# A change to a kernel

A Trainium2 kernel in raw Bass. Each change is traced through the code before it is run; then its result is given, and at the end why.

## The inputs

From the reference program:

~~~python
D_MODEL = 2048
BATCH = 1
SEQ = 256
DEPTH = 2
D_MIX = D_MODEL
HEAD_DIM = 128
N_HEADS_A = 8
N_HEADS_B = 8
D_A = N_HEADS_A * HEAD_DIM
D_B = N_HEADS_B * HEAD_DIM
IDX_HEADS = 16
IDX_DIM = 64
TOPK_MAX = 256
Q_BLOCK = 128
RET_CHUNK = 128
N_BUCKETS = 32
MAX_EXACT = 16
MAX_DISTANCE = 128
ROPE_BASE = 10000.0
EPS = 1e-6
IN_SIZES = (D_A, HEAD_DIM, HEAD_DIM, D_A, IDX_HEADS * IDX_DIM, IDX_DIM, IDX_HEADS, D_B, D_B, D_B, D_B)
N_IN = 2 * D_A + 2 * HEAD_DIM + IDX_HEADS * IDX_DIM + IDX_DIM + IDX_HEADS + 4 * D_B
DEPTH_2 = 1
PLE_DIM = 256
D_CONV = D_MODEL // 2
CONV_K = 3
D_REC = D_MODEL // 2
HG_HEAD_DIM = 128
HG_HEADS = D_REC // HG_HEAD_DIM
HG_VDIM = D_REC // HG_HEADS
CHUNK = 64
LB_FLOOR = 1e-30
IN_SPLITS = [D_CONV, D_CONV, D_CONV, D_CONV,
             D_REC, D_REC, D_REC, D_REC,
             D_MODEL, D_MODEL]
IN_COLS = sum(IN_SPLITS)
_drawn_inputs = setup_inputs
def setup_inputs(seed=0):
    out = dict(first_inputs(seed))
    for name, value in second_inputs(seed + 1).items():
        if name != "x":
            out[name + "_2"] = value
    return out
def setup_inputs(seed=0):
    import zlib
    import numpy as np
    out = dict(_drawn_inputs(seed))
    spreads = {}
    factors = {'q_norm_gain': 8.0,
     'k_norm_gain': 8.0,
     'ret_norm_gain': 4.968,
     'norm_mix_g_2': 4.236,
     'hg_norm_g_2': 64.0,
     'ple_norm_g_2': 64.0,
     'final_norm_g_2': 7.743,
     'p_2': 8.0,
     'w_ple_gate_2': 8.0,
     'w_ple_proj_2': 8.0}
    for name, (base, spread) in spreads.items():
        noise = np.random.default_rng([zlib.crc32(name.encode()), seed]).standard_normal(out[name].shape)
        drawn = base * np.exp(spread * noise) if base else spread * noise
        out[name] = __import__('jax').numpy.asarray(drawn.astype(out[name].dtype))
    for name, factor in factors.items():
        out[name] = (out[name] * factor).astype(out[name].dtype)
    return out
~~~

## The kernel

This version passes the check below. Parts that the changes do not touch are left out, as marked.

~~~python
from contextlib import ExitStack, contextmanager
import math
import numpy as np
import concourse.bass as bass
from concourse import mybir
F32 = mybir.dt.float32
F32R = mybir.dt.float32r
BF16 = mybir.dt.bfloat16
I32 = mybir.dt.int32
U8 = mybir.dt.uint8
ALU = mybir.AluOpType
ACT = mybir.ActivationFunctionType
AX = mybir.AxisListType.X
ds = bass.ds
P = 128
D = 2048
S = 256
M = S // P
KT = D // P
DEPTH = 2
HD = 128
NH = 8
# ... lines 23 to 45 left out
C_ID = 0
# ... lines 47 to 55 left out
V1 = {"b_mod": (0, 96), "norm_gain": (96, 32)}
V2, _at = {}, 0
for _n, _k in (("c", 16), ("norm_mix_g_2", 16), ("hg_norm_g_2", 8), ("ple_norm_g_2", 16), ("conv_w_2", 24),
               ("lb_param_2", 8), ("ret_norm_gain", 16), ("q_norm_gain", 2), ("k_norm_gain", 2)):
    V2[_n] = (_at, _k)
    _at += _k
NV2 = _at
LEVELS = 7
KPG = P // NB
# ... lines 65 to 76 stand in the diff
    k[:, C_ID:C_ID + P] = np.eye(P)
    r = np.arange(P)
    k[:, C_MASK:C_MASK + P] = (r[None, :] >= r[:, None])
    k[:, C_MASK + P:C_MASK + 2 * P] = 1.0
    half = HD // 2
    k[:, C_INV:C_INV + half] = np.float32(10000.0) ** (-np.arange(half, dtype=np.float32) / np.float32(half))
    lg = np.log1p(-np.exp2(-5.0 - np.arange(NH)))
    for m in range(M):
# ... lines 85 to 98 left out
class Seen:
    def __init__(self, eng, sem, start=0):
        self.eng, self.sem, self.n, self.i, self.per, self.base = eng, sem, start, None, 0, 0
    def next(self, more=1):
        self.n += more
        return self.n + self.base if self.i is None else self.i * self.per + (self.base + self.n)
    def skip(self, n):
        self.n += n
    def ahead(self, n):
        v = self.next(n)
        self.n -= n
        return v
# ... lines 111 to 121 left out
def build(nc, x, c, positions, rel_bias, norm_gain, w_mod, b_mod, w_in, q_norm_gain, k_norm_gain, ret_norm_gain,
# ... lines 123 to 125 left out
    with ctx:
        def sb(name, shape, dt=F32):
            return ctx.enter_context(nc.sbuf_tensor(name, shape, dt))
        def sem(name):
            return ctx.enter_context(nc.semaphore(name))
        xres = sb("xres", [P, M, D])
        ht_hi = sb("ht_hi", [P, KT, S], F32R)
        ht_lo = sb("ht_lo", [P, KT, S], F32R)
        proj = sb("proj", [P, M, 8192])
        raw = sb("raw", [P, RAW, 4, CH])
        w_hi = sb("w_hi", [P, SPL, 2, CH], F32R)
        w_lo = sb("w_lo", [P, SPL, 2, CH], F32R)
# ... lines 138 to 142 left out
        acol = sb("acol", [P, DEPTH * KT])
# ... lines 144 to 152 left out
        ident = kst[:, C_ID:C_ID + P]
# ... lines 154 to 157 left out
        macc = scr[:, 3072:5120].rearrange("p (b e n) -> p b e n", b=2, e=2)
        macc_h = proj[:, :, 6144:7168].rearrange("p e (b n) -> p b e n", b=2)
        xs = proj[:, :, 0:D]
# ... lines 161 to 174 left out
        def xt(k, n=1):
            return proj[:, k // 8, D + k % 8 * S:D + (k % 8 + n) * S]
# ... lines 177 to 180 left out
        def v2(n, i=0, k=1):
            return vcol[:, P + V2[n][0] + i:P + V2[n][0] + i + k]
# ... lines 183 to 210 left out
        def level_views(dst, src, levels_of=range(LEVELS)):
            for n in levels_of:
                h = 64 >> n
                dv, sv = (a.rearrange("p (n two t) -> p n two t", two=2, t=h) for a in (dst[:, n, :], src))
                yield (n, (dv[:, :, 0, :], sv[:, :, 0, :]), (dv[:, :, 1, :], sv[:, :, 1, :]),
                       sv[:, :, 0, h - 1:h].broadcast_to([P, S // (2 * h), h]))
        def of_layer(l):
            return lambda k: (one(acol, l * KT + k), one(modc, l * 48 + k))
        def of_outputs(l):
            return lambda k: None if k < NH else v2("ret_norm_gain", l * NH + k - NH)
        def gains(name):
            return lambda k: v2(name, k)
        acc = ctx.enter_context(nc.psum_tensor("acc", [P, 2, M, CH], F32))
        tps = ctx.enter_context(nc.psum_tensor("tps", [P, 2, CH], F32))
        sps = ctx.enter_context(nc.psum_tensor("sps", [P, 2, CH], F32))
        key_cols, bias_cols = sps[:, 0, :], sps[:, 1, :]
        gates = nc.dram_tensor("gates", (DEPTH * KT, P), F32, kind="Internal").ap()
        embedded = nc.dram_tensor("embedded", (S, D), F32, kind="Internal").ap()
        p_in = proj[:, :, 2304:2560]
        pt_hi, pt_lo = ht_hi[:, 4:6, :], ht_lo[:, 4:6, :]
# ... lines 231 to 242 left out
        raw_landed = [sem(f"raw_landed{j}") for j in range(RAW)]
        hi_ready = sem("hi_ready")
        raw_read = sem("raw_read")
        split_used = sem("split_used")
        acc_taken = sem("acc_taken")
# ... lines 248 to 252 left out
        mod_summed = sem("mod_summed")
# ... lines 254 to 258 left out
        gate_out = sem("gate_out")
        gate_bc = sem("gate_bc")
        s_levels = sem("s_levels")
        rb_zeroed = sem("rb_zeroed")
        buckets_ready = sem("buckets_ready")
        pick_ready = sem("pick_ready")
        xs_ready = sem("xs_ready")
        xt_turned = sem("xt_turned")
# ... lines 267 to 272 stand in the diff
        onehot_used = sem("onehot_used")
        bias_ready = sem("bias_ready")
        rot_ready = sem("rot_ready")
        sums_ready = sem("sums_ready")
        squares_ready = sem("squares_ready")
        row_summed = sem("row_summed")
        root_ready = sem("root_ready")
        rstd_ready = sem("rstd_ready")
        turn_in = sem("turn_in")
        turned = sem("turned")
        turn_hi = sem("turn_hi")
        turn_lo = sem("turn_lo")
# ... lines 285 to 379 left out
        def landed_start(t):
            return sum(32 if j % 10 < 8 else 16 for j in range(t % RAW, t + 1, RAW))
# ... lines 382 to 389 left out
        def slots_of_chunks():
            plan, item, piece = [{}, {}], 0, 4 * 8
            for l in range(DEPTH):
                for k in range(0 if l else 2, NCH + 5):
                    rows, mods = [], {}
                    for j in range(4):
                        rows.append(item % RAW)
                        item += 1
                        if 2 * j + 1 in PIECES[l].get(k, ()):
                            mods[2 * j + 1] = piece // 4, piece % 4, item % RAW
                            item, piece = item + 1, piece + 1
                    plan[l][k] = rows, mods
                assert item % RAW == 0 and piece % 4 == 0
            return plan
        PLAN = slots_of_chunks()
        SUM_AT, TAKE_AT = {}, {}
        for l in range(DEPTH):
            for k in range(0 if l else 2, NCH + 5):
                for x, (n, q, slot) in PLAN[l][k][1].items():
                    if q == 3:
                        SUM_AT[n], TAKE_AT[n] = (l, k, 7), (l, k + 1, 3)
                        if 8 <= k < 11:
                            at = k if x == 1 else k + 1
# ... lines 413 to 420 stand in the diff
        def home(n):
            if 12 <= n < 16 or n == 23:
                return macc_h[:, (n + n // 23) % 2, :, :]
            return macc[:, n % 2, :, :]
        block = ctx.enter_context(nc.Block())
        @block.sync
        def _(sp):
            free = Seen(sp, raw_read)
# ... lines 429 to 440 left out
            def pieces(src, col, n, width=CH, kts=4):
                for j in range(RAW):
                    sp.wait_ge(raw_read, free.next(2))
                    sp.dma_start(raw[:, j, 0:kts, 0:width], src(j, col, width)).then_inc(raw_landed[j], 16)
            def land(slot, src, width=CH):
                sp.wait_ge(raw_read, free.next(2))
                sp.dma_start(raw[:, slot, :, 0:width], src).then_inc(raw_landed[slot], 16)
            for i in range(4):
                for j in range(8):
                    slot = (10 * i + j) % RAW
                    sp.wait_ge(raw_read, free.next(2))
                    for b in range(2):
                        sp.dma_start(raw[:, slot, :, :].rearrange("p (k a) n -> p k a n", a=2)[:, :, b, :],
                                     wm[0][:, 2 * j:2 * j + 2, b * D + i * CH:b * D + (i + 1) * CH])\
                          .then_inc(raw_landed[slot], 16)
                for g in range(2):
                    land((10 * i + 8 + g) % RAW, full(wi[0])(i, CHUNKS[g] * CH, CH))
            for l in range(DEPTH):
                for k, g in enumerate(CHUNKS + [NCH] + [0, 1, 2, 3]):
# ... lines 460 to 463 left out
                    for j in range(4):
                        land(rows[j], w(j, g * CH, width), width)
                        if 2 * j + 1 in mods:
                            n, q, slot = mods[2 * j + 1]
                            land(slot, full(wm[n // 12])(q, n % 12 * CH, CH))
                if l == 0:
                    for j in range(RAW):
                        sp.wait_ge(raw_read, free.next(2))
                        sp.dma_start(raw[:, j, 0:2, :], wp2[:, :, j * CH:(j + 1) * CH]).then_inc(raw_landed[j], 16)
# ... lines 473 to 489 left out
        def _(pe):
            pe.sem_inc(split_used, SPL)
            pe.sem_inc(turned, 2)
            pe.sem_inc(mod_summed, 2)
            pe.sem_inc(qn_turned, 2)
            pe.sem_inc(hg_turned, 1)
            pe.sem_inc(cv_turned, 2)
            lo = Seen(pe, raw_read, 8)
            taken = Seen(pe, acc_taken)
            t_in, t_lo = Seen(pe, turn_in), Seen(pe, turn_lo)
            def layer_pair(p):
# ... lines 501 to 504 left out
                for e in range(2):
                    for m in range(M):
                        o, col = e * S + m * P, (2 * p + e) * P
                        tr = pe.transpose(tps[:, p % 2, o:o + P], xl[:, m, col:col + P], ident)
                    tr.then_inc(turned, 1)
            def layer_ready(x):
                if x < 6:
                    layer_pair(x + 2)
                if x < 8:
                    t_lo.skip(2)
                    pe.wait_ge(turn_lo, t_lo.ahead(2))
            def gemm(turns, halves, group, width=CH, side=None, side_per=None, at=None,
# ... lines 517 to 519 left out
                def last_by_rows(n):
                    buf = (n // group + base) % 2
                    for m in range(M):
                        for x, (slot, kts) in enumerate(halves[n:]):
                            if m == 0:
                                pe.wait_ge(raw_read, lo.next(reads))
                            for u, kt in enumerate(kts):
                                hi_m, lo_m = (a[:, kt, m * P:(m + 1) * P] for a in (ht_hi, ht_lo))
# ... lines 528 to 530 left out
                                mm = pe.matmul(o, lo_m, w_hi[:, slot, u, 0:width], start=False,
# ... lines 532 to 536 left out
                def body(t, first):
                    for x, (slot, kts) in enumerate(halves):
# ... lines 539 to 545 left out
                        if x % group == 0:
                            pe.wait_ge(acc_taken, taken.next())
                        pe.wait_ge(raw_read, lo.next(reads))
                        for u, kt in enumerate(kts):
                            for m in range(M):
                                hi_m, lo_m = (a[:, kt, m * P:(m + 1) * P] for a in (ht_hi, ht_lo))
# ... lines 552 to 555 left out
                                mm = pe.matmul(o, lo_m, w_hi[:, slot, u, 0:width], start=False, stop=stop)
                        mm.then_inc(split_used, 1)
                        if at:
# ... lines 559 to 561 left out
                            if (l, k, x % 8) in SUMS:
                                n = SUMS[l, k, x % 8]
                                if 8 <= k < 12:
                                    pe.wait_ge(qt_ready, qtr.ahead(2))
                                if k == 12:
                                    pe.wait_ge(rqt_ready, rq.ahead(2))
# ... lines 568 to 583 left out
            def early_pair(p, source, wait):
                if p == 0:
                    early[0] = t_lo.n
                wait(p)
                for e in range(2):
                    pe.wait_ge(turn_lo, t_lo.ahead(0))
                    for m in range(M):
                        o = e * S + m * P
                        tr = pe.transpose(tps[:, p % 2, o:o + P], source(2 * p + e, m), ident)
                tr.then_inc(turned, 2)
                t_lo.skip(2)
# ... lines 595 to 604 left out
            def early_ready(x):
                if x < 8:
                    pe.wait_ge(turn_lo, early[0] + 2 * x + 4)
# ... lines 608 to 611 left out
            pe.transpose(tps[:, 0, 0:P], vcol[:, 0:P], ident)
            pe.transpose(tps[:, 0, P:P + NV2], xn[0:NV2, 0, 0, :], ident[0:NV2, 0:NV2]).then_inc(vec_turned, 1)
            m_taken = Seen(pe, mod_taken)
            m_ready = Seen(pe, mod_ready)
            def mod_sums(src, parts=1):
# ... lines 617 to 619 left out
                for j in range(4):
                    for e in range(parts):
                        mm = pe.matmul(tps[:, 1, j:j + 1], src[:, e, j * P:(j + 1) * P], ones,
                                       start=e == 0, stop=e == parts - 1)
                mm.then_inc(mod_summed, 1)
            def spread_keys(n):
# ... lines 626 to 629 left out
                for e in range(CH // w):
                    at = P * (g0 + e)
                    mm = pe.matmul(key_cols[:, e * w:(e + 1) * w], key_pick[:, at:at + P], b_t, start=True, stop=True)
                mm.then_inc(keys_spread, 1)
            def look_up(n):
# ... lines 635 to 638 left out
                for e in range(CH // w):
                    for m in range(w // P):
                        c = (n % 4 * (CH // w) + e) * KPG * NH + m * S
                        mm = pe.matmul(bias_cols[:, c:c + KPG * NH], onehot[:, n % 2, e * w + m * P:e * w + (m + 1) * P],
                                       rb_diag, start=True, stop=True)
                mm.then_inc(onehot_used, 1)
# ... lines 645 to 648 left out
            def steps(n, count):
                for j in range(n, n + count):
                    if j < 23:
                        spread_keys(j + 1)
                    look_up(j)
            def pair_sums():
                pe.wait_ge(mod_taken, m_taken.next())
                m_taken.skip(1)
                pe.wait_ge(mod_ready, m_ready.next())
                for b in range(2):
                    for j in range(4):
# ... lines 660 to 705 stand in the diff
            qn, qtr, prb, ptr, yr = (Seen(pe, s) for s in (qn_ready, qt_ready, probs_ready, pt_ready, y_ready))
            rq, rs, rt = (Seen(pe, s) for s in (rqt_ready, rst_ready, ret_taken))
            rd = Seen(pe, rot_done, 2)
            kr, gt = Seen(pe, k_ready), Seen(pe, gate_rows)
            def index_queries(g):
                for b in range(2):
                    for m in range(M):
                        o = QI + (2 * g + b) * P
                        tr = pe.transpose(tps[:, 0, b * S + m * P:b * S + (m + 1) * P], proj[:, m, o:o + P], ident)
                tr.then_inc(qi_turned, 1)
# ... lines 716 to 722 left out
            def index_start(t, x, first):
                if x == 12:
                    pe.wait_ge(acc_taken, taken.ahead(1))
                    pe.wait_ge(k_ready, kr.next())
                    for m in range(M):
                        tr = pe.transpose(tps[:, 0, m * P:(m + 1) * P], xn[:, 0, m, :], ident)
                    tr.then_inc(k_turned, 1)
# ... lines 730 to 740 left out
            def gate_columns(l):
                pe.wait_ge(mod_taken, 1 + 12 * (l + 1))
                pe.transpose(tps[0:KT, 0, 0:P], modc[:, l * 48 + 32:l * 48 + 48], ident).then_inc(gate_turned, 1)
            def gate_and_keys(l, x):
                if x == 4 and l == 0:
                    gate_columns(l)
                if x == 10:
# ... lines 748 to 750 left out
                    for m in range(M):
                        tr = pe.transpose(tps[:, 0, S + m * P:S + (m + 1) * P], xn[:, 1, m, :], ident)
                    tr.then_inc(k_turned, 1)
            def heads(t, x, first):
                if first and x == 0:
                    pe.wait_ge(kt_ready, ktt.next())
                    pe.wait_ge(mod_taken, m_taken.ahead(1))
                if x % 8 == 5:
                    pe.wait_ge(mod_taken, m_taken.ahead(1))
# ... lines 760 to 763 left out
                for b in range(2):
                    if x % 8 == 0:
                        pe.wait_ge(qn_ready, qn.next())
                        for m in range(M):
                            tr = pe.transpose(tps[:, b, m * P:(m + 1) * P], xn[:, b, m, :], ident)
                        tr.then_inc(qn_turned, 1)
# ... lines 770 to 775 left out
                    if x % 8 == 5:
                        pe.wait_ge(probs_ready, prb.next())
                        for n in range(3):
                            tr = pe.transpose(tps[:, b, n * P:(n + 1) * P], lg[:, b, n * P:(n + 1) * P], ident)
                        tr.then_inc(probs_turned, 1)
# ... lines 781 to 787 left out
            def retention(l, u):
                p, n = u // 4, u % 4
                if 4 <= u <= 16 and n == 0:
                    for b in range(2):
                        h = 2 * (p - 1) + b
                        pe.wait_ge(rst_ready, rs.next())
                        pe.wait_ge(acc_taken, 2 + LAYER * l + (12 if p <= 2 else 13))
# ... lines 795 to 799 left out
                if u < 16 and n == 0:
                    pe.wait_ge(mod_taken, m_taken.ahead(1))
                for b in range(2):
                    h = 2 * p + b
                    if u < 16 and n == 0:
                        pe.wait_ge(rot_done, rd.next())
                        for w, col in enumerate((QB, KB)):
                            for m in range(M):
                                tr = pe.transpose(tps[:, b, w * S + m * P:w * S + (m + 1) * P],
                                                  proj[:, m, col + h * HD:col + (h + 1) * HD], ident)
                        tr.then_inc(rqk_turned, 1)
                    if u < 16 and n == 2:
                        if p == 0:
                            pe.wait_ge(y_ready, yr.ahead(2))
# ... lines 814 to 834 left out
            def embedding_turned(t, x, first):
                if x == 11:
                    pe.wait_ge(p_landed, 16)
                    for k in range(2):
                        for m in range(M):
                            o = k * S + m * P
                            tr = pe.transpose(tps[:, 0, o:o + P], p_in[:, m, k * P:(k + 1) * P], ident)
# ... lines 842 to 899 left out
            def hgrn(t, x, first):
                g, n, c = 2 * t + x // 8, x % 8, x // 8
                begin = first and x < 8
                if n == 1:
                    pe.wait_ge(hg_in, hin.next())
                    for b in range(2):
                        for m in range(M):
                            tr = pe.transpose(tps[:, 0, b * S + m * P:b * S + (m + 1) * P], xn[:, b, m, :], ident)
# ... lines 908 to 919 left out
            def conv_turn(b, u=True, gate=True):
                pe.wait_ge(cv_in, cin.next())
                pe.wait_ge(cv_y, cy.next())
                for m in range(M):
                    if u:
                        tr = pe.transpose(tps[:, b, m * P:(m + 1) * P], xn[:, b, m, :], ident)
                    if gate:
                        tr = pe.transpose(tps[:, b, S + m * P:S + (m + 1) * P], lgc[:, b, m, :], ident)
# ... lines 928 to 931 left out
            def conv_second(t, x, first):
                if x in (2, 3, 5, 6):
                    conv_turn((2, 3, 5, 6).index(x) % 2, gate=False)
                if 10 <= x < 14:
                    if x == 10:
                        pe.wait_ge(hg_y, 1 + NH)
                    for b in range(2):
# ... lines 939 to 941 left out
                        for m in range(M):
                            tr = pe.transpose(tps[:, b, m * P:(m + 1) * P], proj[:, m, col:col + P], ident)
# ... lines 944 to 979 left out
        def _(act):
# ... lines 981 to 991 left out
            slot_free = Seen(act, split_used)
# ... lines 993 to 999 left out
            def split(turns, nh, group, width=CH, halves=2, evac=None, side=None, side_per=None, at=None,
# ... lines 1001 to 1007 left out
                def body(t, first):
                    for x in range(nh):
# ... lines 1010 to 1027 left out
                        if first and prior and x == 3:
                            last, n = prior
                            act.wait_ge(split_used, results.next(8))
# ... lines 1031 to 1043 left out
            def turn_tile(k, scale):
                act.wait_ge(turned, t_out.next())
                act.activation(ht_hi[:, k, :], tps[:, k % 2, 0:S], ACT.Copy, scale=scale).then_inc(turn_hi, 1)
            def layer_pair(p, scales):
# ... lines 1048 to 1050 left out
                else:
                    act.wait_ge(turned, t_out.next(2))
                    if p >= 2:
                        act.wait_ge(turn_lo, 2 + 2 * KT + 2 * (p - 1))
# ... lines 1055 to 1060 left out
                act.activation(ht_hi[:, 2 * p:2 * p + 2, :], h32[:, p % 2, :, :], ACT.Copy).then_inc(turn_hi, 2)
            def early_pair(p, gain=None):
                act.wait_ge(turned, t_out.next(2))
                for e in range(2):
                    k = 2 * p + e
                    act.activation(ht_hi[:, k, :], tps[:, p % 2, e * S:(e + 1) * S], ACT.Copy,
                                   **({"scale": gain(k)} if gain and gain(k) is not None else {})).then_inc(turn_hi, 1)
# ... lines 1068 to 1082 left out
            def row_root():
                act.wait_ge(row_summed, rsum.next())
                act.activation(st[:, 2:4], st[:, 0:2], ACT.Sqrt, bias=eps, scale=1.0 / D).then_inc(root_ready, 1)
            act.wait_ge(vec_turned, 1)
            link(act.activation(vcol[:, :], tps[:, 0, 0:P + NV2], ACT.Copy))
            act.activation(v2("c", 0, KT), v2("c", 0, KT), ACT.Silu).then_inc(vec_ready, 1)
# ... lines 1089 to 1094 left out
            def bias_out(j):
# ... lines 1096 to 1102 left out
                if j < 4:
                    for m in range(M):
                        r = act.activation(o[:, m, :, :], i[:, m, :, :], ACT.Copy)
                else:
                    r = act.activation(o, i, ACT.Copy)
                r.then_inc(bias_ready, 1)
            def steps(n, count):
                for j in range(n, n + count):
                    o = onehot[:, j % 2, :]
                    act.wait_ge(keys_spread, j + 1)
                    if j >= 2:
                        act.wait_ge(onehot_used, j - 1)
                    act.activation(o, key_cols, ACT.Abs, bias=kst[:, C_NB:C_NB + 1]).then_inc(spread_read, 1)
                    act.wait_ge(spread_read, j + 1)
                    act.activation(o, o, ACT.Relu, bias=ones, scale=-1.0).then_inc(onehot_ready, 1)
                    if j % 4 == 0 and j:
                        bias_out(j // 4 - 1)
            def turned_rows(k):
                act.wait_ge(xt_turned, k // 2 + 1)
                act.activation(xt(k, 2), tps[:, 0, :], ACT.Copy).then_inc(xt_ready, 1)
            def scaled_rows(i):
                if i == 0:
                    act.wait_ge(rstd_ready, 1)
                for m in range(M):
                    act.activation(xs[:, m, i * CH:(i + 1) * CH], xres[:, m, i * CH:(i + 1) * CH], ACT.Copy,
                                   scale=st[:, 22 + m:23 + m]).then_inc(xs_ready, 1)
            def formed_tiles(i):
                act.wait_ge(columns_ready, i + 1)
                for k in (4 * i, 4 * i + 2):
                    for e in range(2):
                        scale, bias_col = of_layer(0)(k + e)
                        act.activation(xt(k + e), xt(k + e), ACT.Identity, scale=scale, bias=bias_col).then_inc(tiles_formed, 1)
# ... lines 1135 to 1164 stand in the diff
            rr, ktn, qtn, dr = (Seen(act, s) for s in (sums_ready, k_turned, qi_turned, dots_ready))
            qnt, mx, pbt = Seen(act, qn_turned, 2), Seen(act, max_ready), Seen(act, probs_turned)
            rqt_t, rout, rvar = Seen(act, rqk_turned), Seen(act, ret_out), Seen(act, ret_var)
            from_embedding = [0, 0]
            def embedding_tiles(t, x, first):
                if x == 15:
                    act.wait_ge(p_turned, 1)
                    act.activation(pt_hi, tps[:, 0, :].rearrange("p (k t) -> p k t", t=S), ACT.Copy).then_inc(p_hi, 1)
            def embedding_out(t, x, first):
                if first and x in (0, 1):
                    for c in (2 * x, 2 * x + 1):
                        if c == 0:
                            act.wait_ge(rstd_ready, 4)
                        act.activation(xl[:, 0, c * CH:(c + 1) * CH], xres[:, 0, c * CH:(c + 1) * CH], ACT.Copy,
                                       scale=st[:, 22:23]).then_inc(rows_scaled[0], 1)
                if first and x in (-1, 0, 1, 4):
                    g = (-1, 0, 1, 4).index(x)
                    act.wait_ge(split_used, from_embedding[0] + g + 1)
                    act.activation(emb[:, :, g * CH:(g + 1) * CH], acc[:, (from_embedding[1] + g) % 2, :, :], ACT.Copy)\
                       .then_inc(acc_taken, 1)
            gtu, grd, gout = Seen(act, gate_turned), Seen(act, gate_rows), Seen(act, gate_out)
            def scaled_by_row(o, b, func):
                for m in range(M):
                    r = act.activation(o[:, m, :], acc[:, b, m, :], func, scale=st[:, 22 + m:23 + m])
                r.then_inc(acc_taken, 1)
            def row_steps(x, wait, count):
# ... lines 1191 to 1194 left out
                if x == 10:
                    row_root()
                    act.wait_ge(rstd_ready, count)
            def to_proj(width=CH, func=ACT.Copy, base=0, step=CH, rows=False):
                def evac(g, b):
                    if rows:
                        return scaled_by_row(proj[:, :, ds(base + g * step, width)], b, func)
                    act.activation(proj[:, :, ds(base + g * step, width)], acc[:, b, :, 0:width], func)\
                       .then_inc(acc_taken, 1)
                return evac
            for l in range(DEPTH):
                first_acc = 2 + LAYER * l
                def index_keys(t, x, first):
                    if l and x == 4:
                        act.wait_ge(acc_taken, first_acc)
# ... lines 1210 to 1214 left out
                    if x == 15:
                        act.wait_ge(k_turned, ktn.next())
                        act.activation(kit, tps[:, 0, 0:S], ACT.Copy).then_inc(kt_ready, 1)
# ... lines 1218 to 1221 left out
                def index_queries():
                    act.wait_ge(qi_turned, qtn.next())
                    act.activation(qt, tps[:, 0, :].rearrange("p (b t) -> p b t", b=2), ACT.Copy).then_inc(qit_ready, 1)
# ... lines 1225 to 1229 left out
                def gate_columns():
                    act.wait_ge(gate_turned, gtu.next())
                    act.activation(ttmp[0:KT, P:2 * P], tps[0:KT, 0, 0:P], ACT.Copy).then_inc(gate_rows, 1)
                def gates_out(l):
                    act.wait_ge(gate_rows, grd.next())
                    act.dma_start(gates[l * KT:(l + 1) * KT, :], ttmp[0:KT, P:2 * P]).then_inc(gate_out, 16)
                def norms(t, x, first):
# ... lines 1237 to 1246 left out
                    if x == 9:
                        if l == 0:
                            gates_out(l)
                        act.wait_ge(acc_taken, first_acc + 5)
                        act.activation(proj[:, :, GA:GA + DA], proj[:, :, GA:GA + DA], ACT.Silu).then_inc(ga_ready, 1)
                    if x == 14:
                        act.wait_ge(k_turned, ktn.next())
                        act.activation(ktile, tps[:, 0, S:2 * S], ACT.Copy, scale=v2("k_norm_gain", l)).then_inc(kt_ready, 1)
                def probs_columns():
                    for b in range(2):
                        act.wait_ge(probs_turned, pbt.next())
                        act.activation(pt[:, b, :], tps[:, b, 0:384], ACT.Copy).then_inc(pt_ready, 1)
# ... lines 1259 to 1492 left out
        def _(dve):
# ... lines 1494 to 1505 left out
            hi = Seen(dve, hi_ready)
            results = Seen(dve, split_used, SPL)
            groups = [0]
            t_hi, t_lo = Seen(dve, turn_hi), Seen(dve, turn_lo)
            def split(turns, nh, group, width=CH, halves=2, evac=None, side=None, side_per=None, at=None,
# ... lines 1511 to 1517 left out
                def body(t, first):
                    for x in range(nh):
# ... lines 1520 to 1536 left out
                        if at and x % 8 in mods:
                            n, q, slot = mods[x % 8]
# ... lines 1539 to 1567 left out
            def layer_pair(p, scales):
# ... lines 1569 to 1579 left out
                dve.tensor_tensor(ht_lo[:, 2 * p:2 * p + 2, :], h32[:, p % 2, :, :], ht_hi[:, 2 * p:2 * p + 2, :].bitcast(F32),
                                  ALU.subtract).then_inc(turn_lo, 2)
            def early_pair(p, gain=None):
                dve.wait_ge(turn_hi, t_hi.next(2))
                for e in range(2):
                    k = 2 * p + e
                    src, h, o = tps[:, p % 2, e * S:(e + 1) * S], ht_hi[:, k, :].bitcast(F32), ht_lo[:, k, :]
# ... lines 1587 to 1591 left out
                    r.then_inc(turn_lo, 1)
# ... lines 1593 to 1617 left out
            lp = v2("lb_param_2", 0, NH)
            dve.tensor_tensor(lb_t[:, 0, :], lp, lp, ALU.subtract).then_inc(lb_stats, 1)
            m_free, m_sum = Seen(dve, mod_summed), Seen(dve, mod_summed, 2)
            m_land = [Seen(dve, s) for s in raw_landed]
            own = Seen(dve, raw_read, 8)
            def mod_piece(to, q, slot, one_sum=False):
                if q == 0:
                    dve.wait_ge(mod_summed, m_free.next())
                dve.wait_ge(raw_landed[slot], m_land[slot].next(16))
                for u in range(2):
                    if q or u:
                        dve.wait_ge(raw_read, own.ahead(0))
                    for e in range(2):
                        kt = 4 * q + 2 * u + e
                        if q == 0 and u == 0:
                            r = dve.tensor_scalar(to[:, e, :], raw[:, slot, 2 * u + e, :], v2("c", kt), None, ALU.mult)
                        else:
                            r = dve.scalar_tensor_tensor(to[:, e, :], raw[:, slot, 2 * u + e, :], v2("c", kt),
                                                         to[:, e, :], ALU.mult, ALU.add)
                    r.then_inc(raw_read, 1)
                    own.skip(1)
                if q == 3 and one_sum:
                    dve.wait_ge(raw_read, own.ahead(0))
                    dve.tensor_tensor(to[:, 0, :], to[:, 0, :], to[:, 1, :], ALU.add).then_inc(mod_ready, 1)
            def mod_take(cm):
                dve.wait_ge(mod_summed, m_sum.next())
                dve.tensor_tensor(modc[:, ds(cm * 4, 4)], tps[:, 1, 0:4], vcol[:, ds(V1["b_mod"][0] + cm * 4, 4)],
                                  ALU.add).then_inc(mod_taken, 1)
            root, accs = Seen(dve, root_ready), Seen(dve, acc_taken, 2)
            sqr = Seen(dve, squares_ready)
            def row_sum():
                dve.wait_ge(squares_ready, sqr.next(8))
                dve.tensor_reduce(st[:, 0:2], st[:, 56:64].rearrange("p (m g) -> p m g", m=M), AX, ALU.add)\
# ... lines 1651 to 1662 left out
            def angles():
# ... lines 1664 to 1667 left out
                link(dve.tensor_scalar(ang_n, ang, 1.0 / (2 * math.pi), big, ALU.mult, ALU.add))
                link(dve.tensor_scalar(ang_n, ang_n, -big, None, ALU.add))
# ... lines 1670 to 1673 left out
                for cc in (c1, c2, c3):
                    link(dve.scalar_tensor_tensor(ang, ang_n, -cc, ang, ALU.mult, ALU.add))
# ... lines 1676 to 1678 left out
            def lower_bound():
# ... lines 1680 to 1682 left out
                link(dve.tensor_tensor(lb_t[:, 1, :], lb_t[:, 0, :], lb_t[:, 0, :], ALU.subtract))
                link(dve.tensor_scalar(lb_t[:, 1, :], lb_t[:, 1, :], 0.0, 1.0 - 1e-6, ALU.max, ALU.min))
                dve.tensor_scalar(lbc[:, 0:NH], lb_t[:, 1, :], -1.0, 1.0, ALU.mult, ALU.add)
                link(dve.tensor_scalar(lbc[:, NH:2 * NH], lb_t[:, 1, :], 1e-30, None, ALU.max))
            modc_pairs, b_pairs = (a[:, o:o + 2 * KT].rearrange("p (a k) -> p a k", a=2) for a, o in
                                   ((modc, 0), (vcol, V1["b_mod"][0])))
            def columns(i):
                at = slice(4 * i, 4 * i + 4)
                dve.wait_ge(mod_summed, m_sum.next(2))
                dve.tensor_tensor(modc_pairs[:, :, at], tps[:, 1, 0:8].rearrange("p (a k) -> p a k", a=2), b_pairs[:, :, at],
                                  ALU.add).then_inc(mod_taken, 2)
# ... lines 1694 to 1714 stand in the diff
                        row_inverse()
# ... lines 1716 to 1735 stand in the diff
            du, rsr, rtk, rrt = Seen(dve, dots_used, 1), Seen(dve, rs_ready), Seen(dve, ret_taken, 2), Seen(dve, ret_root)
            gar, mbr = Seen(dve, ga_ready), Seen(dve, idx_causal)
            mbd = Seen(dve, mb_ready)
            mtk = Seen(dve, mod_taken, 1)
            mtk.skip(8)
            def gains_of_layer(l):
                dve.wait_ge(mod_taken, mtk.next(12))
                dve.scalar_tensor_tensor(acol[:, l * KT:(l + 1) * KT], modc[:, l * 48 + KT:l * 48 + 2 * KT], 1.0,
                                         v1("norm_gain", l * KT, KT), ALU.add, ALU.mult).then_inc(scale_ready, 1)
# ... lines 1745 to 1757 left out
            for l in range(DEPTH):
# ... lines 1759 to 1763 left out
                def index_sum(k):
                    for e in range(2):
                        dve.wait_ge(relu_ready, rl.next())
                        dve.wait_ge(dots_used, du.next())
                        for m in range(M):
                            o = slice(0, P) if m == 0 else slice(P, 384)
                            w = WI + 2 * k + e
                            r = dve.scalar_tensor_tensor(idx[:, o], sps[:, e, o], proj[:, m, w:w + 1], idx[:, o],
                                                         ALU.mult, ALU.add)
                        r.then_inc(dots_used, 1)
                def index(t, x, first):
                    if x == 4:
                        dve.wait_ge(acc_taken, accs.next(3))
                    if x >= 4 and x % 2 == 0:
                        index_sum(x // 2 - 2)
                def squares(a, z):
                    for m in range(M):
# ... lines 1781 to 1783 left out
                        r = dve.tensor_reduce(st[:, 4 + 9 * m + a:4 + 9 * m + z], w.rearrange("p (h d) -> p h d", d=HD),
                                              AX, ALU.add)
# ... lines 1786 to 1793 left out
                def norms_and_selection(t, x, first):
                    if x == 0 or x == 2:
                        index_sum(6 + x // 2)
                    if x == 2:
                        dve.wait_ge(dots_used, du.ahead(1))
                        dve.sem_inc(idx_ready, 1)
                    if x == 4:
                        dve.wait_ge(acc_taken, accs.next(3))
# ... lines 1802 to 1814 left out
                    if x == 13:
                        dve.wait_ge(acc_taken, accs.next())
# ... lines 1817 to 1954 left out
            def hgrn_merge():
                dve.wait_ge(hg_a, har.next())
                for r in range(5):
                    dve.sem_inc(dve_passed, 1)
                    src = (sps[:, r // 2, r % 2 * S:(r % 2 + 1) * S] if r < 4 else tps[:, 1, 0:S])\
# ... lines 1960 to 2086 left out
            def add_x(g, b):
                xs = xres[:, :, ds(g * CH, CH)]
# ... lines 2089 to 2094 left out
            def weighted(g):
                dve.wait_ge(acc_taken, accs.next())
                e, xs = (a[:, :, g * CH:(g + 1) * CH] for a in (emb_in, xres))
# ... lines 2098 to 2125 left out
        def _(pool):
# ... lines 2127 to 2151 left out
            xs = Seen(pool, acc_taken, 2)
# ... lines 2153 to 2281 left out
~~~

## The check

Each version is built for the chip and then run in the instruction-level simulator with its race detector on. The run must end, and the outputs must be finite and agree with the reference within bounds. A version can fail by a data race, a semaphore race, a deadlock, NaN or inf, wrong values, a read of memory that it has not written, or a refusal by the build. The simulator fills memory that was never written with NaN and refuses most reads of bytes that still belong to an earlier tile.

## Change 1, to the kernel above

~~~diff
--- before.py
+++ after.py
@@ -65,12 +65,12 @@
 CHUNKS = [6, 5, 4, 3, 2, 1, 0, 7, 8, 9, 10, 11, 12, 13]
 FULL = (1, 3, 5, 7)
 PIECES = [{2: FULL, 3: FULL, 4: FULL, 5: FULL, 6: (1, 3), 8: (1, 3, 7), 9: FULL, 10: FULL, 11: (1, 3, 5),
-           12: (7,), 13: (3, 7), 14: (7,), 15: (1, 3), 16: FULL, 17: FULL, 18: (1, 3)},
+           12: (7,), 13: (1, 3, 7), 15: (1, 3), 16: FULL, 17: FULL, 18: (1, 3)},
           {1: (3, 7), 2: (1, 3, 7), 3: (1, 3, 7), 4: (1, 5), 5: (1, 5), 6: (1, 3), 8: (1, 3)}]
 RAW = 4
 SPL = 4
 TURNS = {p + 1: p for p in range(8)}
-STEPS = [(6, 1, 4), (1, 1, 4), (1, 1, 4), (1, 0, 0)]
+STEPS = [(7, 6), (0, 6), (0, 5), (0, 0)]
 LAYER = NCH + 1 + 4 + 4
 def constants():
     k = np.zeros((P, C_N), np.float32)
@@ -267,6 +267,7 @@
         xt_ready = sem("xt_ready")
         columns_ready = sem("columns_ready")
         tiles_formed = sem("tiles_formed")
+        early_read = sem("early_read")
         keys_spread = sem("keys_spread")
         spread_read = sem("spread_read")
         onehot_ready = sem("onehot_ready")
@@ -413,8 +414,8 @@
                             SUM_AT[n], TAKE_AT[n] = (l, at, 1), (l, at, 5)
                         if k == 11:
                             SUM_AT[n], TAKE_AT[n] = (l, k + 1, 2), (l, k + 1, 6)
-                        if k == 14:
-                            SUM_AT[n], TAKE_AT[n] = (l, k + 1, 7), (l, k + 2, 3)
+                        if k == 13:
+                            SUM_AT[n], TAKE_AT[n] = (l, k + 2, 7), (l, k + 3, 3)
                         if k == 18:
                             SUM_AT[n], TAKE_AT[n] = (l, k, 5), None
         SUMS, TAKES = ({v: n for n, v in d.items() if v} for d in (SUM_AT, TAKE_AT))
@@ -660,46 +661,55 @@
                         mm = pe.matmul(tps[:, 1, 4 * b + j:4 * b + j + 1], macc[:, b, 0, j * P:(j + 1) * P], ones,
                                        start=True, stop=True)
                 mm.then_inc(mod_summed, 2)
-            n = 0
-            for i, (a, c, d) in enumerate(STEPS):
-                if i == 0:
-                    steps(0, a)
-                for k in (4 * i, 4 * i + 2):
-                    pe.wait_ge(xs_ready, M * (i + 1))
-                    if k:
-                        pe.wait_ge(xt_ready, k // 2)
-                    for e in range(2):
-                        for m in range(M):
-                            o = e * S + m * P
-                            tr = pe.transpose(tps[:, 0, o:o + P], xs[:, m, (k + e) * P:(k + e + 1) * P], ident)
-                    tr.then_inc(xt_turned, 1)
+            def turn_rows(k):
+                pe.wait_ge(xs_ready, M * (k // 4 + 1))
+                if k:
+                    pe.wait_ge(xt_ready, k // 2)
+                for e in range(2):
+                    for m in range(M):
+                        o = e * S + m * P
+                        tr = pe.transpose(tps[:, 0, o:o + P], xs[:, m, (k + e) * P:(k + e + 1) * P], ident)
+                tr.then_inc(xt_turned, 1)
+            def quarter_half(i, g, h):
+                if g == 0:
+                    t_lo.skip(2)
+                    pe.wait_ge(turn_lo, t_lo.ahead(2))
+                pe.wait_ge(raw_read, 8 + 20 * i + 16 + 2 * g + h + 1)
+                for u in range(2):
+                    kt = 4 * i + 2 * h + u
+                    for m in range(M):
+                        hi_m, lo_m = (t[:, kt, m * P:(m + 1) * P] for t in (ht_hi, ht_lo))
+                        o = acc[:, g, m, :]
+                        pe.matmul(o, hi_m, w_hi[:, 2 * g + h, u, :], start=kt == 0, stop=False)
+                        pe.matmul(o, hi_m, w_lo[:, 2 * g + h, u, :], start=False, stop=False)
+                        mm = pe.matmul(o, lo_m, w_hi[:, 2 * g + h, u, :], start=False, stop=kt == KT - 1)
+                mm.then_inc(split_used, 1)
+            pe.wait_ge(acc_taken, taken.next(2))
+            steps(0, 6)
+            turn_rows(0)
+            turn_rows(2)
+            n = 6
+            for i, (a, d) in enumerate(STEPS):
+                pair_sums()
                 if i:
-                    steps(n, a)
-                pair_sums()
-                steps(n + a, c)
-                n += a + c
-                lo.skip(16)
-                for g in range(2):
-                    if i == 0:
-                        pe.wait_ge(acc_taken, taken.next())
-                    for h in range(2):
-                        if g == 0:
-                            t_lo.skip(2)
-                            pe.wait_ge(turn_lo, t_lo.ahead(2))
-                        pe.wait_ge(raw_read, lo.next())
-                        slot = 2 * g + h
-                        for u in range(2):
-                            kt = 4 * i + 2 * h + u
-                            for m in range(M):
-                                hi_m, lo_m = (t[:, kt, m * P:(m + 1) * P] for t in (ht_hi, ht_lo))
-                                o = acc[:, g, m, :]
-                                pe.matmul(o, hi_m, w_hi[:, slot, u, :], start=kt == 0, stop=False)
-                                pe.matmul(o, hi_m, w_lo[:, slot, u, :], start=False, stop=False)
-                                mm = pe.matmul(o, lo_m, w_hi[:, slot, u, :], start=False, stop=kt == KT - 1)
-                        mm.then_inc(split_used, 1)
-                        if d:
-                            steps(n, 1)
-                            n += 1
+                    quarter_half(i - 1, 1, 1)
+                else:
+                    steps(6, 1)
+                    n = 7
+                quarter_half(i, 0, 0)
+                if i < 3:
+                    turn_rows(4 * i + 4)
+                    steps(n, 1)
+                quarter_half(i, 0, 1)
+                if i < 3:
+                    turn_rows(4 * i + 6)
+                    steps(n + 1, 1)
+                quarter_half(i, 1, 0)
+                if i < 3:
+                    steps(n + 2, d - 2)
+                n += d
+            quarter_half(3, 1, 1)
+            lo.skip(80)
             pe.wait_ge(bias_ready, 6)
             ktt, dots = Seen(pe, kt_ready), Seen(pe, dots_used, 0)
             qit = Seen(pe, qit_ready)
@@ -1135,30 +1145,33 @@
                     act.wait_ge(tiles_formed, k + 2)
                     act.activation(ht_hi[:, k:k + 2, :], xt(k, 2).rearrange("p (e t) -> p e t", e=2), ACT.Copy)\
                        .then_inc(turn_hi, 2)
-            n = 0
-            for i, (a, c, d) in enumerate(STEPS):
+            def quarter_rounded(i, g, h):
+                t = 10 * i + 8 + g
+                if h == 0:
+                    act.wait_ge(raw_landed[t % RAW], landed_start(t))
+                act.wait_ge(split_used, slot_free.next())
+                act.activation(w_hi[:, 2 * g + h, :, :], raw[:, t % RAW, 2 * h:2 * h + 2, :], ACT.Copy).then_inc(hi_ready, 1)
+            steps(0, 3)
+            row_root()
+            steps(3, 3)
+            scaled_rows(0)
+            turned_rows(0)
+            turned_rows(2)
+            n = 7
+            for i, (a, d) in enumerate(STEPS):
+                for g, h in ((0, 0), (0, 1), (1, 0)):
+                    quarter_rounded(i, g, h)
                 if i == 0:
-                    steps(0, a)
-                    row_root()
-                    scaled_rows(0)
-                for k in (4 * i, 4 * i + 2):
-                    turned_rows(k)
-                if i:
-                    steps(n, a)
-                for g in range(2):
-                    t = 10 * i + 8 + g
-                    for h in range(2):
-                        if h == 0:
-                            act.wait_ge(raw_landed[t % RAW], landed_start(t))
-                        act.wait_ge(split_used, slot_free.next())
-                        act.activation(w_hi[:, 2 * g + h, :, :], raw[:, t % RAW, 2 * h:2 * h + 2, :], ACT.Copy)\
-                           .then_inc(hi_ready, 1)
-                steps(n + a, c)
+                    steps(6, 1)
                 formed_tiles(i)
+                quarter_rounded(i, 1, 1)
                 if i < 3:
                     scaled_rows(i + 1)
-                steps(n + a + c, d)
-                n += a + c + d
+                    turned_rows(4 * i + 4)
+                    steps(n, 1)
+                    turned_rows(4 * i + 6)
+                    steps(n + 1, d - 1)
+                n += d
             bias_out(5)
             results.skip(8)
             groups[0] += 2
@@ -1694,21 +1707,38 @@
                 dve.wait_ge(mod_taken, 1 + 2 * (i + 1))
                 dve.scalar_tensor_tensor(acol[:, at], modc[:, KT + 4 * i:KT + 4 * i + 4], 1.0,
                                          v1("norm_gain", 4 * i, 4), ALU.add, ALU.mult).then_inc(columns_ready, 1)
+            def modulate(i, j):
+                slot = (10 * i + j) % RAW
+                dve.wait_ge(raw_landed[slot], m_land[slot].next(32))
+                for u in range(2):
+                    kt, src, to = 2 * j + u, raw[:, slot, 2 * u:2 * u + 2, :], macc[:, :, u, :]
+                    if j == 0:
+                        dve.tensor_scalar(to, src, v2("c", kt), None, ALU.mult).then_inc(early_read, 1)
+                    else:
+                        dve.wait_ge(raw_read, own.ahead(-1))
+                        dve.scalar_tensor_tensor(to, src, v2("c", kt), to, ALU.mult, ALU.add).then_inc(raw_read, 1)
+                        own.skip(1)
+            def first_read(i):
+                dve.wait_ge(early_read, 2 * i + 2)
+                dve.wait_ge(raw_read, own.ahead(0))
+                dve.sem_inc(raw_read, 2)
+                own.skip(2)
+            def quarter_low(i, g, h):
+                dve.wait_ge(hi_ready, hi.next())
+                dve.tensor_tensor(w_lo[:, 2 * g + h, :, :], raw[:, (10 * i + 8 + g) % RAW, 2 * h:2 * h + 2, :],
+                                  w_hi[:, 2 * g + h, :, :].bitcast(F32), ALU.subtract).then_inc(raw_read, 1)
+                own.skip(1)
+            def tiles_low(k):
+                dve.wait_ge(turn_hi, t_hi.next(2))
+                t_lo.skip(2)
+                dve.tensor_tensor(ht_lo[:, k:k + 2, :], xt(k, 2).rearrange("p (e t) -> p e t", e=2),
+                                  ht_hi[:, k:k + 2, :].bitcast(F32), ALU.subtract).then_inc(turn_lo, 2)
+            m_free.skip(8)
+            modulate(0, 0)
             for i in range(4):
-                dve.wait_ge(mod_summed, m_free.next(2))
-                for j in range(8):
-                    slot = (10 * i + j) % RAW
-                    dve.wait_ge(raw_landed[slot], m_land[slot].next(32))
-                    for u in range(2):
-                        kt, src = 2 * j + u, raw[:, slot, 2 * u:2 * u + 2, :]
-                        if j == 0:
-                            r = dve.tensor_scalar(macc[:, :, u, :], src, v2("c", kt), None, ALU.mult)
-                        else:
-                            dve.wait_ge(raw_read, own.ahead(-1))
-                            r = dve.scalar_tensor_tensor(macc[:, :, u, :], src, v2("c", kt), macc[:, :, u, :],
-                                                         ALU.mult, ALU.add)
-                        r.then_inc(raw_read, 1)
-                        own.skip(1)
+                first_read(i)
+                for j in range(1, 8):
+                    modulate(i, j)
                     if i == 0 and j == 3:
                         row_sum()
                     if i == 0 and j == 5:
@@ -1716,20 +1746,15 @@
                 dve.wait_ge(raw_read, own.ahead(0))
                 dve.tensor_tensor(macc[:, :, 0, :], macc[:, :, 0, :], macc[:, :, 1, :], ALU.add).then_inc(mod_ready, 1)
                 for g in range(2):
-                    t = (10 * i + 8 + g) % RAW
-                    m_land[t].skip(16)
-                    for h in range(2):
-                        if g and h:
-                            columns(i)
-                        dve.wait_ge(hi_ready, hi.next())
-                        dve.tensor_tensor(w_lo[:, 2 * g + h, :, :], raw[:, t, 2 * h:2 * h + 2, :],
-                                          w_hi[:, 2 * g + h, :, :].bitcast(F32), ALU.subtract).then_inc(raw_read, 1)
-                        own.skip(1)
-                for k in (4 * i, 4 * i + 2):
-                    dve.wait_ge(turn_hi, t_hi.next(2))
-                    t_lo.skip(2)
-                    dve.tensor_tensor(ht_lo[:, k:k + 2, :], xt(k, 2).rearrange("p (e t) -> p e t", e=2),
-                                      ht_hi[:, k:k + 2, :].bitcast(F32), ALU.subtract).then_inc(turn_lo, 2)
+                    m_land[(10 * i + 8 + g) % RAW].skip(16)
+                for g, h in ((0, 0), (0, 1), (1, 0)):
+                    quarter_low(i, g, h)
+                columns(i)
+                if i < 3:
+                    modulate(i + 1, 0)
+                tiles_low(4 * i)
+                tiles_low(4 * i + 2)
+                quarter_low(i, 1, 1)
             results.skip(16)
             groups[0] += 2
             rl, sc, lbr, prb, ho = (Seen(dve, s) for s in (relu_ready, scores_ready, lb_ready, probs_ready, heads_out))
~~~

### Trace

1. Hunks in diff order.
- `PIECES[0]`: key 13 goes from `(3, 7)` to `(1, 3, 7)` and key 14 goes. `STEPS` becomes pairs `(a, d)`.
- New semaphore `early_read`.
- The `SUM_AT`/`TAKE_AT` special case moves from `k == 14` to `k == 13`.
- TensorE: `turn_rows`, `quarter_half`, a new order. Touches `tps` bank 0, `tps` bank 1 (`pair_sums`), `acc`, `sps`, `split_used`, `raw_read`, `turn_lo`.
- ScalarE: `quarter_rounded`, the fourth rounding after `formed_tiles`, the row turns of the next quarter earlier. Touches `w_hi`, `xs`, `xt`, `ht_hi`.
- VectorE: `modulate`, `first_read`, `quarter_low`, `tiles_low`. Touches `macc`, `w_lo`, `ht_lo`, `raw_read`, `early_read`.

2. Piece plan. Pieces start at 32, so n=8. Keys 2 to 5 give n=8..11. Key 6 gives q0,q1 of n=12; key 8 gives its q2,q3 and q0 of n=13. Key 9 gives q1,q2,q3 and q0 of n=14; key 10 likewise, q0 of n=15; key 11 finishes n=15. Key 12 x=7 is q0 of n=16. New key 13 gives q1 (x=1), q2 (x=3), q3 (x=7). The q3 entry yields SUM (0,15,7) and TAKE (0,16,3), exactly the old points (14+1, 14+2). Item and piece totals are unchanged, so both asserts hold. Layer 1 has no piece at key 13. `home(16)` is `macc[:, 0]`, occupied since key 12 x=7 either way, and `mod_piece` waits on TensorE only for q==0. The gemm lines that count piece reads are left out; other keys already use x=1, and the printed plan is read by the SP, which lands in the same order.

3. Number of steps. TensorE: 0..5, then 6; i=0 gives 7, 8, 9..12, n=13; i=1 gives 13, 14, 15..18, n=19; i=2 gives 19, 20, 21..23, n=24; i=3 none. ScalarE: 0..2, 3..5, 6; then 7, 8..12; 13, 14..18; 19, 20..23. Both make 24, each once and ascending.

4. `raw_read` arithmetic. The base is 8. Item t is issued at 2(t+1), so it needs items 0..t-4 read. Old order per quarter: 16 modulation reads, 4 low-part reads. New: `modulate(i,0)` puts its two on `early_read`, and `first_read` adds 2 to `raw_read`. Values in quarter i: 8+20i after all earlier, +2 after `first_read`, +16 after j=7, +17..+20 after the four `quarter_low`. `quarter_half` waits for `8 + 20 * i + 16 + 2 * g + h + 1`, giving 25, 26, 27, 28 for i=0, matching. `lo.skip(80)` equals four times 16+4.

5. Could a slot be refilled before its early read? Item 10 (slot 2) is read by `modulate(1, 0)` before `quarter_low(0,1,1)`. Item 14 reuses slot 2 and needs 30. After `quarter_low(0,1,1)` the value is 28; only `first_read(1)` makes 30, after `wait_ge(early_read, 4)`. Item 13, slot 1 of item 9, needs 28, which only `quarter_low(0,1,1)` supplies. Item 12 needs 26, after both low parts of item 8. Closed.

6. Is the bare `dve.sem_inc(raw_read, 2)` ordered? The Trainium skill's PSUM page warns that a sequencer-only increment is no completion signal. Here `wait_ge(early_read, 2*i+2)` and `wait_ge(raw_read, own.ahead(0))` stand before it; both sources are increments on the engine instructions, and all earlier `raw_read` increments have arrived. `early_read` totals 2, 4, 6, 8, with waits 2, 4, 6, 8. No later increment can pass it, as j=1 is behind it.

7. Landing counts. Item 10, slot 2: items 2, 6, 10 give 96, as `m_land` does. Item 12, slot 0: 32+32+16+32 = 112; the skip for item 8 comes before. ScalarE's `landed_start(9)` is 32+32+16 = 80; slot 1 gets nothing more until item 13. Closed.

8. `macc` reuse. `modulate(i+1, 0)` overwrites it while TensorE may read it in `pair_sums`? `columns(i)` stands before and waits `mod_summed` at 2+2(i+1), incremented by the last matmul of `pair_sums(i)`. That matmul followed `mod_ready`, so the VectorE add is finished too. For j=1, `first_read` waited for both early writes. `m_free.skip(8)` replaces four `next(2)`. In `tps` bank 1, `pair_sums` waits `mod_taken` 1, 3, 5, 7; `columns` adds 2 each. No collision.

9. `xt` read after write on ScalarE. `formed_tiles(i)` reads what `turned_rows` wrote. `columns_ready` comes after `quarter_low(i,1,0)`, whose `hi_ready` belongs to a ScalarE instruction later than `turned_rows(4i+2)`. ScalarE is strict FIFO per the skill's TensorE page, so that chain covers the write. In-place forming still waits `tiles_formed`. TensorE's `turn_rows(4)` waits `xs_ready` 4 and `xt_ready` 2, so `tps` bank 0 was read out; `turn_rows(6)` waits 3.

10. `w_hi`/`w_lo` reuse. Rounding (1,0,0) waits `split_used` 5, (1,0,1) 6, (1,1,0) 7, (1,1,1) 8. TensorE increments 4+1..4+4 in that order, the last at `quarter_half(0,1,1)` in i=1. Each slot's last reader is done. The groups in `acc` start at kt=0 in (0,g,0) and stop at kt=15 in (3,g,1), start flags only there, with no other writer of `acc` between.

11. Deadlock, i=0. TensorE: steps 0..5, rows 0 and 2, `pair_sums`, step 6, half (0,0). ScalarE does steps 0..2, then `row_root` needs VectorE j=3, which needs only landings and squares. Step 6 follows three roundings that need items 8, 9, so reads up to item 5. `formed_tiles(0)` needs `columns(0)`, thus `pair_sums(0)`, already passed. VectorE's `modulate(1,0)` needs item 10, gated by reads to item 6. Then `tiles_low`, then `quarter_low(0,1,1)` after ScalarE's fourth rounding. `turn_rows(4)` follows half (0,0), whose `turn_lo` 4 does not need it.

12. Deadlock, i=1 and i=3. ScalarE's first three roundings need halves (0,0,0), (0,0,1), (0,1,0), all before `pair_sums(1)`. Its fourth needs (0,1,1), right after `pair_sums(1)`, which needs only VectorE's j=1..7. `columns(1)` sits after the third low part, before the fourth, so no circle. Steps 9..12 pair with ScalarE's 8..12 before its next roundings. At i=3 fourth rounding needs 16, given by (2,1,1) after `pair_sums(3)`. Closed.

13. `turn_lo`: base 2; half (i,0,h) waits 4+4i+2h, and two `tiles_low` add 4 per quarter. Halves with g=1 come later on TensorE. `acc_taken` 2 is now taken at once; the priming line is left out, but the old code took the same two values before any evacuation.

14. Weighing. No counter disagrees, and no wait cycle appears. The riskiest access is the early write of `macc` and early read of item 10(i+1); `columns(i)` and `first_read` close them. What remains is left-out lines around the piece at key 13. The forecast is a pass.

Verdict before the run: it passes the check (chance of passing: 87 in 100).

### Result

The version passed the check. It also gave the right result on a Trainium2 chip.

## Why change 1 passed

A near version failed with a semaphore race:

~~~text
SemaphoreRace: SP (I-103) waits for semaphore $113 raw_read >= 28, which can be met by DVE (I-12583) (incremented it to 27), DVE (I-12596) (incremented it to 28) and also by DVE (I-12583) (incremented it to 27), DVE (I-12598) (incremented it to 30): on hardware the wait may pass after either.
~~~

From that version to this one:

~~~diff
--- before.py
+++ after.py
@@ -1721,4 +1721,5 @@
             def first_read(i):
                 dve.wait_ge(early_read, 2 * i + 2)
+                dve.wait_ge(raw_read, own.ahead(0))
                 dve.sem_inc(raw_read, 2)
                 own.skip(2)
~~~

The easiest place to break is `first_read`. `modulate(i, 0)` reports its two reads on `early_read`, and `dve.sem_inc(raw_read, 2)` adds them to `raw_read` later. That increment sits on no compute instruction, so by itself it is not behind the last low part, `quarter_low(i-1, 1, 1)`. The Trainium skill's PSUM page says a sequencer-only increment is no completion signal.

At the start of quarter 1 the count has to be 8 + 16 + 4 = 28. `dve.wait_ge(raw_read, own.ahead(0))` waits for exactly 28, so only then can the value become 30.

The near version lacks that line. Its message shows SP waiting for `raw_read >= 28`, met by I-12596 (to 28) or by I-12598 (to 30). Likely I-12596 is `quarter_low(0, 1, 1)`, I-12598 is the bare increment, and the wait is that of item 13, which refills slot 1. From 27 the bare increment alone gives 29, and SP could overwrite item 9 while its second half is still being read.

The deciding rule comes from the message: a wait must not be satisfiable by an increment that is ordered neither after the wait nor after the increments that the wait counts. The early `macc` writes are kept safe by `columns(i)`, which waits for `mod_summed` from `pair_sums(i)` first. How the near version behaves on a chip is not run.

The trace in hindsight. The forecast was right. Step 6 decided it: it tested the bare `sem_inc`, cited the completion rule and named both waits in front of it. Step 5 supplied the consequence, that item 13 needs 28 and only `quarter_low(0,1,1)` may supply it, which is the value in the near version's message. Recounted: low parts at 25 to 28, `first_read(1)` to 30, landings 96, 112 and 80, step numbers 0 to 23, `split_used` 5 to 8. Steps 2 and 13 leaned on left-out lines, the gemm's read counts at key 13 and the priming of `acc_taken`; the passing run settles both doubts for the simulator, and the correct chip result agrees for that run.

To carry over. When reads are reported on a second semaphore and added later to the shared count by a bare `sem_inc`, check that a wait for the full shared count, or an explicit drain where all the counted instructions are that engine's own, stands directly before it, so that the increment cannot overtake an instruction still in flight and release the DMA that refills its buffer.
